# A change to a kernel

A Trainium2 kernel in raw Bass. Each change is traced through the code before it is run; then its result is given, and at the end why.

## The inputs

From the reference program:

~~~python
D_MODEL = 1024
BATCH = 1
SEQ = 256
DEPTH = 1
DEC_BATCH = 8
DEC_SEQ = 8
PAST_LEN = 2048
PAGE_SIZE = 128
RET_HEADS = 4
RET_DK = 128
RET_DV = 256
RET_QK = RET_HEADS * RET_DK
RET_V = RET_HEADS * RET_DV
ROPE_BASE = 10000.0
SSM_INNER = 2 * D_MODEL
SSM_HEADDIM = 64
SSM_HEADS = SSM_INNER // SSM_HEADDIM
SSM_GROUPS = 4
SSM_DSTATE = 128
CONV_WIDTH = 4
CONV_DIM = SSM_INNER + 2 * SSM_GROUPS * SSM_DSTATE
DT_MIN = 0.001
DT_MAX = 0.1
CHUNK = 128
N_EXPERTS = 32
TOP_K = 4
D_FF = D_MODEL
SWIGLU_LIMIT = 7.0
SWIGLU_ALPHA = 1.702
MOE_BLOCK = 128
EPS = 1e-6
IN_PROJ_DIM = 2 * RET_QK + 2 * RET_V + SSM_INNER + CONV_DIM + SSM_HEADS + 2 * D_MODEL
kernel_name = 'retnet_mamba2_gptoss_hybrid_step'
~~~

The reference program's inputs, by name, type and shape:

~~~text
x_prompt: float32 [1, 256, 1024]
x_sample: float32 [8, 8, 1024]
state_ret: float32 [1, 8, 4, 128, 256]
state_ssm: float32 [1, 8, 32, 64, 128]
state_conv: float32 [1, 8, 3, 3072]
norm_mix: float32 [1, 1024]
w_in: float32 [1, 1024, 10272]
ret_norm: float32 [1, 4, 256]
w_out_ret: float32 [1, 1024, 1024]
conv_w: float32 [1, 4, 3072]
conv_b: float32 [1, 3072]
dt_bias: float32 [1, 32]
a_log: float32 [1, 32]
d_skip: float32 [1, 32]
ssm_norm: float32 [1, 2048]
w_out_ssm: float32 [1, 2048, 1024]
w_out: float32 [1, 1024, 1024]
norm_ffn: float32 [1, 1024]
w_router: float32 [1, 1024, 32]
b_router: float32 [1, 32]
w_gate_up: float32 [1, 32, 1024, 2048]
b_gate_up: float32 [1, 32, 2048]
w_down: float32 [1, 32, 1024, 1024]
b_down: float32 [1, 32, 1024]
norm_final: float32 [1024]
~~~

## The kernel

This version passes the check below. Parts that the changes do not touch are left out, as marked.

~~~python
from contextlib import ExitStack, contextmanager
import math
import numpy as np
import concourse.bass as bass
from concourse import mybir
F32 = mybir.dt.float32
BF16 = mybir.dt.bfloat16
I32 = mybir.dt.int32
U32 = mybir.dt.uint32
ALU = mybir.AluOpType
ACT = mybir.ActivationFunctionType
AX = mybir.AxisListType
P = 128
D_MODEL = 1024
SEQ, DEC_BATCH, DEC_SEQ, PAST_LEN = 256, 8, 8, 2048
TOKENS = SEQ + DEC_BATCH * DEC_SEQ
TILES = 3
ROWS = (128, 128, 64)
# ... lines 19 to 22 left out
SSM_HEADS, HEADDIM, GROUPS, DSTATE = 32, 64, 4, 128
# ... lines 24 to 27 left out
TAPS = 4
N_EXPERTS, TOP_K, D_FF = 32, 4, 1024
# ... lines 30 to 32 left out
CH = 512
# ... lines 34 to 37 left out
LANES = 64
PAIRS = DEC_BATCH // 2
HS = PAIRS * DEC_SEQ
MAX_OVER = 20
# ... lines 42 to 44 left out
SLOTS = 9
SLOT = 4096
PHYS = (6, 7, 2, 3, 4, 5, 0, 1, 8)
CHUNKS = 6
# ... lines 49 to 53 left out
def constants():
# ... lines 55 to 57 left out
    same = js // DEC_SEQ == is_ // DEC_SEQ
# ... lines 59 to 61 left out
    def rows(a):
        out = np.zeros((P, a.shape[1]), f)
        out[:a.shape[0]] = a
        return out
# ... lines 66 to 71 left out
    parts = {
# ... lines 73 to 94 left out
        "experts": np.tile(np.arange(N_EXPERTS)[None], (P, 1)),
# ... lines 96 to 102 left out
        "lanes": np.tile(np.arange(LANES)[None], (P, 1)),
# ... lines 104 to 114 left out
        self.eng, self.sem, self.n, self.at = eng, sem, 0, 0
    def link(self, ins):
        ins.then_inc(self.sem, 1)
        self.n += 1
        self.eng.wait_ge(self.sem, self.at + self.n)
# ... lines 120 to 131 left out
def program(nc, x_all, cst, parc, rowp, norm_final, w_in, w_out_ret, w_out_ssm, w_out, w_router,
# ... lines 133 to 135 left out
    with ExitStack() as ctx:
        def sb(name, shape, dt=F32):
            return ctx.enter_context(nc.sbuf_tensor(name, shape, dt))
        def sem(name):
            return ctx.enter_context(nc.semaphore(name))
        CST = sb("CST", [P, CW])
        X = sb("X", [P, TILES, D_MODEL])
        PARC = sb("PARC", [P, 24 * TAPS + 24 + 16 + 8 + 8 + 8 + 24 * 24 + 8])
# ... lines 144 to 146 left out
        ARENA = sb("ARENA", [P, 38912])
        TEMPS = sb("TEMPS", [P, 4608])
        SMALL = sb("SMALL", [P, 1472])
        def const(name, width, r=P, start=0):
            return CST[0:r, C[name] + start:C[name] + start + width]
# ... lines 152 to 168 left out
        def region(a, n):
            return ARENA[:, a:a + n]
# ... lines 171 to 217 left out
        RMS = small(32)
# ... lines 219 to 229 left out
        PS = [ctx.enter_context(nc.psum_tensor(f"PS{n}", [P, 512], F32)) for n in range(8)]
# ... lines 231 to 409 left out
        def tensor_mixer(pe):
# ... lines 411 to 445 left out
            for k in range(KT):
                part = slice(SSM_HEADS * (k % 4), SSM_HEADS * (k % 4 + 1))
                mm = pe.matmul(PS[3][part, 0:TOKENS], WDT[:, k, :], HT[:, k, :], start=(k < 4), stop=(k >= 4),
                               tile_position=(0, SSM_HEADS * (k % 4)))
# ... lines 450 to 471 left out
            def turned_sums():
                pe.wait_ge(turn_evac, turns_to("x", 11))
                for t in range(TILES):
                    r = ROWS[t]
                    for n in range(3):
                        mm = pe.matmul(PS[7][SSM_HEADS * n:SSM_HEADS * (n + 1), TOK0[t]:TOK0[t] + r], DTA[0:r, t, :],
                                       const("upto_s" if t == 2 else "upto", r, r), start=True, stop=True,
                                       tile_position=(0, SSM_HEADS * n))
# ... lines 480 to 595 left out
            def retain_sample():
                pe.wait_ge(score_ready, 3)
                for half in range(2):
                    for h in range(RET_HEADS):
                        mm = pe.matmul(CROSS_RET[HS * h:HS * (h + 1), RET_DV * half:RET_DV * (half + 1)],
# ... lines 601 to 603 left out
                                       skip_group_check=True)
# ... lines 605 to 633 left out
            def cross(p):
                pe.wait_ge(masks_ready, 2 * p + 1)
                for half in range(2):
# ... lines 637 to 639 left out
                    for g in range(GROUPS):
                        pe.matmul(CROSS_SSM[half][HS * g:HS * (g + 1), :], CTM[p % 2][:, g, tok],
                                  SSM_IN[at][:, GW * g:GW * (g + 1)], start=(p == 0), stop=(p == PAIRS - 1),
                                  tile_position=(0, HS * g), skip_group_check=True)
                    for h in range(RET_HEADS):
                        mm = pe.matmul(CROSS_RET[HS * h:HS * (h + 1), RET_DV * half:RET_DV * (half + 1)],
                                       QTM[p % 2][:, h, tok], RET_IN[at][:, RET_DV * h:RET_DV * (h + 1)],
                                       start=False, stop=(p == PAIRS - 1), tile_position=(0, HS * h),
                                       skip_group_check=True)
                    mm.then_inc(cross_mm, 1)
            def update(p, n):
# ... lines 651 to 657 left out
                for e, h in enumerate(heads_of):
                    for half in range(2):
                        tok = slice(HS * half, HS * (half + 1))
                        if u < 4:
                            mm = pe.matmul(banks[half][:, :], BM[tok, P * u:P * (u + 1)],
                                           XEND[tok, GW * u:GW * (u + 1)], start=True, stop=True,
                                           tile_position=(HS * half, 0))
# ... lines 665 to 765 left out
        def scalar_mixer(act):
# ... lines 767 to 782 left out
            with act.Fori(0, 3) as j:
                for s in range(2):
                    for m in range(4):
# ... lines 786 to 790 left out
                        act.activation(
                            raw[:, PROMPT_RAW + 1:RAW].rearrange("p (b i) -> p b i", b=DEC_BATCH)[:, :, TAPS - 1:],
                            PS[4 * s + m][:, SAMPLE].rearrange("p (b i) -> p b i", b=DEC_BATCH),
                            ACT.Copy).then_inc(raw_ready, 1)
# ... lines 795 to 799 left out
            for place, (kind, i) in enumerate(BESIDE_QKV):
                if kind in ("x", "b", "qk"):
# ... lines 802 to 812 left out
                    act.activation(dst, src, ACT.Copy).then_inc(turn_evac, 1)
# ... lines 814 to 854 left out
            act.activation(RMS[:, 4:12], RMS[:, 4:12], ACT.Sqrt).then_inc(deviation, 1)
# ... lines 856 to 888 left out
            act.activation(RMS[:, 12:16], RMS[:, 12:16], ACT.Sqrt).then_inc(deviation, 1)
            def gate_out(i):
                act.wait_ge(gate_mm, i + 1)
                act.activation(SG[:, i, :], GATE_BANKS[i % 8][:, 0:TOKENS], ACT.Sigmoid).then_inc(gate_evac, 1)
# ... lines 893 to 905 left out
            act.activation(RMS[:, 16:28], RMS[:, 16:28], ACT.Sqrt).then_inc(deviation, 1)
# ... lines 907 to 915 left out
        def vector_mixer(dve, chain):
            dve.sem_inc(conv_done, 8)
            dve.memset(RMS, 1.0).then_inc(rms_init, 1)
# ... lines 919 to 954 left out
            dve.tensor_copy(DT_PARTS, PS[3][:, 0:TOKENS]).then_inc(dt_copied, 1)
# ... lines 956 to 1005 left out
            dve.tensor_scalar(ONE_HEAD[0:96, :], const("experts", SSM_HEADS, 96), const("mod32", 1, 96), None,
                              ALU.is_equal)
# ... lines 1008 to 1034 left out
            def weigh(u):
# ... lines 1036 to 1040 left out
                dve.tensor_tensor(v, v, cb.unsqueeze(1).to_broadcast([r, HPG, r]), ALU.mult).then_inc(wts_ready, 1)
            def spread(ap):
                return heads(ap, HPG, HEADDIM)
# ... lines 1044 to 1166 left out
            for n in range(8):
                dve.wait_ge(oa_mm, n + 1)
                dve.tensor_tensor(SG[:, n, :], SG[:, n, :], PS[n][:, 0:TOKENS], ALU.mult).then_inc(oa_evac, 1)
# ... lines 1170 to 1191 left out
            dve.tensor_copy(UPTO16[:, 0:P], const("before", P))
            dve.tensor_copy(UPTO16[:, P:2 * P], const("ones", P)).then_inc(wr_ready, 1)
# ... lines 1194 to 1201 left out
        def pool_mixer(pool, chain):
# ... lines 1203 to 1259 left out
            for p in range(PAIRS - 1):
                if p >= 1:
                    pool.wait_ge(cross_mm, 2 * p)
                masks_across(p + 1)
# ... lines 1264 to 1270 stand in the diff
        L4 = region(38336, 320)
        IN_LANE = region(36864, 384).bitcast(BF16).rearrange("p (n c) -> p n c", c=LANES)
        IN_COL = region(37248, 192).bitcast(BF16).rearrange("p (n c) -> p n c", c=N_EXPERTS)
        IN_TOKEN = region(37440, 192).bitcast(BF16).rearrange("p (n c) -> p n c", c=N_EXPERTS)
# ... lines 1275 to 1287 stand in the diff
        def temp(n):
            nonlocal o
            o += n
            assert o <= 2848
            return TEMPS[:, o - n:o]
        def tiles(ap, n):
            return ap.rearrange("p (t n) -> p t n", n=n)
        TOP8 = tiles(temp(24), 8)
# ... lines 1296 to 1298 left out
        TAKEN = tiles(temp(48).bitcast(BF16), 32)
# ... lines 1300 to 1321 left out
        SELECT_OF = temp(N_EXPERTS // 2).bitcast(BF16)
        SELB = temp(LANES // 2).bitcast(BF16)
        FOUND, HIGH, EMPTY, AT = (temp(N_EXPERTS) for _ in range(4))
        TOKEN_F = temp(N_EXPERTS)
        GATE_OF = temp(N_EXPERTS)
        TOKEN = temp(N_EXPERTS).bitcast(I32)
        LOOP_TOKEN_F = temp(LOOP_COLS)
        LOOP_GATE_OF = temp(LOOP_COLS)
# ... lines 1330 to 1336 stand in the diff
        s_slot = [sem(f"slot_{n}_in") for n in range(SLOTS)]
# ... lines 1338 to 1347 stand in the diff
            def __init__(self, part):
                self.gathered, self.x_turned, self.x_ready = (
                    sem(part + "gathered"), sem(part + "x_turned"), sem(part + "x_ready"))
                self.slot_used, self.glu_ready, self.lin_ready, self.silu_ready = (
                    sem(part + "slot_used"), sem(part + "glu_ready"), sem(part + "lin_ready"),
                    sem(part + "silu_ready"))
                self.act_ready, self.act_turned, self.actt_ready = (
                    sem(part + "act_ready"), sem(part + "act_turned"), sem(part + "actt_ready"))
                self.y_ready, self.spread_ready, self.spread_mm = (
                    sem(part + "y_ready"), sem(part + "spread_ready"), sem(part + "spread_mm"))
        loop, line = Steps("loop_"), Steps("line_")
        select_ready = sem("select_ready")
        end_mm, end_squares, end_var, end_dev, out_ready = (
            sem("end_mm"), sem("end_squares"), sem("end_variance"), sem("end_deviation"), sem("out_ready"))
        index_set, index_seen = sem("index_set"), sem("index_seen")
        ACC = PS[0:5]
        G_BANK, L_BANK, Y_BANK = PS[5], PS[6], PS[7]
        LAST = N_EXPERTS - 1
        EARLY = 16
        ON_LINE = [0] + list(range(2, N_EXPERTS))
        AFTER_LOOP = ON_LINE[EARLY]
        EARLY_CHUNKS, LATE_CHUNKS = CHUNKS * EARLY, CHUNKS * (N_EXPERTS - 2 - EARLY)
# ... lines 1370 to 1373 left out
        def place(e):
            return ON_LINE.index(e) + 1
# ... lines 1376 to 1413 left out
        def sync_experts(sp):
            def load_of(c, up, down, slot, done):
                if c < 4:
                    sp.dma_start(up_slot(slot), up_rows(up, c)).then_inc(done, 16)
                else:
                    sp.dma_start(down_slot(slot), down_rows(down, c - 4)).then_inc(done, 16)
            def load(late, chunk):
                slot = slot_of(late, chunk)
                for e in ON_LINE:
# ... lines 1423 to 1428 left out
                    if down <= chunk < down + 2:
                        to, rows = down_slot(slot), down_rows(w_down[e], chunk - down)
                        if e == LAST and chunk == down + 1:
                            sp.dma_start(to[:, 0:2, :], rows[:, 0:2, :]).then_inc(s_slot[slot], 16)
                            sp.dma_start(to[:, 2:4, :], rows[:, 2:4, :]).then_inc(s_last, 16)
                        else:
                            sp.dma_start(to, rows).then_inc(s_slot[slot], 16)
# ... lines 1436 to 1442 left out
            for n in range(CHUNKS, SLOTS - 1):
                sp.wait_ge(out_mm, 3 * (n - CHUNKS + 1))
                load(False, n)
            sp.wait_ge(h2_ready, TILES)
            sp.dma_start(h2_dram[0:SEQ, :].rearrange("(t p) d -> p t d", p=P), H2[:, 0:2, :]).then_inc(s_h2, 16)
            sp.dma_start(h2_dram[SAMPLE, :], H2[0:NS, 2, :]).then_inc(s_h2, 16)
            sp.wait_ge(s_h2, 32)
            sp.wait_ge(l4_mm, 1)
            sp.wait_ge(bias_ready, 1)
            load(False, SLOTS - 1)
# ... lines 1453 to 1461 stand in the diff
            for n in range(SLOTS - CHUNKS):
                sp.wait_ge(line.slot_used, EARLY_CHUNKS + CHUNKS - SLOTS + 1 + n)
                load(True, n)
            sp.wait_ge(loop_ready, 1)
            n_loop = sp.value_load(N_LOOP[0:1, 0:1], min_val=1, max_val=1 + MAX_OVER)
            with sp.Fori(0, n_loop) as j:
# ... lines 1468 to 1470 left out
                for c in range(CHUNKS):
                    sp.wait_ge(loop.slot_used, j * CHUNKS + (c + 1))
                    load_of(c, up, down, LOOP_SLOTS[c], s_loop[c])
# ... lines 1474 to 1479 stand in the diff
                sp.dma_start(y_out[TOK0[t]:TOK0[t] + r, :], OUT[0:r, t, :]).then_inc(s_y, 16)
            sp.wait_ge(s_y, 16 * TILES)
        def tensor_experts(pe):
            ident = const("ident", P)
            def logits(ks, first):
                for k in ks:
                    part = slice(N_EXPERTS * (k % 4), N_EXPERTS * (k % 4 + 1))
                    mm = pe.matmul(PS[7][part, 0:TOKENS], WR[:, k, :], H2T[:, k, :], start=first, stop=not first,
                                   tile_position=(0, N_EXPERTS * (k % 4)))
# ... lines 1489 to 1505 left out
            pe.wait_ge(taken_ready, 1)
            for t in range(TILES):
                for s in range(t + 1):
                    lhs = UPTO16[0:ROWS[s], 0:P] if s == t else UPTO16[0:ROWS[s], P:2 * P]
                    mm = pe.matmul(PS[7][:, 32 * t:32 * t + 32], lhs, TAKEN[0:ROWS[s], s, :],
                                   start=(s == 0), stop=(s == t))
            mm.then_inc(rank_mm, 1)
            for s in range(TILES):
# ... lines 1514 to 1527 stand in the diff
            def lists(out, of):
                for n in range(TILES * TOP_K):
                    r = ROWS[n // TOP_K]
                    for h in range(2):
                        mm = pe.matmul(out[LANES * h:LANES * (h + 1), :], IN_LANE[0:r, n, :], of[0:r, n, :],
                                       start=(n == 0), stop=(n == TILES * TOP_K - 1), tile_position=(0, LANES * h))
                return mm
            def turn(src, bank, done):
                by_row = src.rearrange("p (c q) -> p q c", q=4)
                for q in range(4):
                    mm = pe.transpose(quads(bank)[:, q, :], by_row[:, q, :], ident)
                mm.then_inc(done, 1)
# ... lines 1540 to 1543 left out
            def up_part(slot, c, done):
                for q in range(2):
                    x = XTE[:, 2 * (c % 2) + q, c // 2, :]
                    for bank, at in ((G_BANK, 0), (L_BANK, D_FF)):
                        for h in range(2):
                            mm = pe.matmul(bank[LANES * h:LANES * (h + 1), :], x,
                                           up_slot(slot)[:, q, at + CH * h:at + CH * (h + 1)], start=False,
                                           stop=(c == 3 and q == 1), tile_position=(0, LANES * h))
                mm.then_inc(done, 1)
            def down_part(slot, c, done, rest=None):
                for q in range(4):
                    if q == 2 and rest is not None:
                        pe.wait_ge(rest, 16)
                    for h in range(2):
                        mm = pe.matmul(Y_BANK[LANES * h:LANES * (h + 1), :], ACTT[:, q, c, :],
# ... lines 1559 to 1583 stand in the diff
                    pe.wait_ge(s_loop[c], n_loop * 16 + 16)
                    return LOOP_SLOTS[c]
                late, up_at, down_at = parts_of(e)
# ... lines 1587 to 1589 left out
            def up(e, between=None):
                if e >= 2:
                    pe.wait_ge(line.actt_ready, place(e) - 1)
                bias(G_BANK, one_hot(e), 0)
                pe.wait_ge(line.x_ready, place(e))
                bias(L_BANK, one_hot(e), D_FF)
                for c in range(4):
                    up_part(wait_chunk(e, c), c, line.slot_used)
                    if between is not None:
                        between(c)
            def down(e):
                pe.wait_ge(line.actt_ready, place(e))
                if e >= 2:
                    pe.wait_ge(line.y_ready, place(e) - 1)
                bias(Y_BANK, one_hot(e), 2 * D_FF)
                for c in range(2):
                    down_part(wait_chunk(e, 4 + c), c, line.slot_used, s_last if e == LAST and c == 1 else None)
# ... lines 1607 to 1618 stand in the diff
                    lists(LISTS[:, 0:N_EXPERTS], IN_TOKEN).then_inc(lists_mm, 1)
                if c == 3:
                    pe.wait_ge(late_ready, 1)
                    lists(LISTS[:, GATES_AT:GATES_AT + LATE_COLS], LATE).then_inc(lists_mm, 1)
            def run(experts, beside=()):
                for i, e in enumerate(experts):
                    up(e, beside[i] if i < len(beside) else None)
                    if i >= 1:
# ... lines 1627 to 1647 stand in the diff
                bias(L_BANK, SELB[0:96, :], D_FF)
                for c in range(4):
                    pe.wait_ge(s_loop[c], j * 16 + 16)
                    up_part(LOOP_SLOTS[c], c, loop.slot_used)
                bias(Y_BANK, SELB[0:96, :], 2 * D_FF)
                pe.wait_ge(loop.act_ready, j + 1)
                turn(ACTB, G_BANK, loop.act_turned)
                pe.wait_ge(loop.actt_ready, j + 1)
                for c in range(2):
                    pe.wait_ge(s_loop[4 + c], j * 16 + 16)
                    down_part(LOOP_SLOTS[4 + c], c, loop.slot_used)
                pe.wait_ge(loop.y_ready, j + 1)
                pe.wait_ge(loop.spread_ready, j + 1)
# ... lines 1661 to 1672 stand in the diff
                    at = 152 + 4 * h + n
                    act.dma_start(PARC[32 * n:32 * n + 32, 736 + 4 * h:740 + 4 * h],
                                  parc[:, at:at + 1].rearrange("(b q) o -> b (q o)", q=4),
                                  allow_slow_non_contiguous=True).then_inc(s_rows, 16)
            act.wait_ge(turn2_evac, 18)
            for n in range(3):
                rows = slice(32 * n, 32 * n + 32)
                act.dma_start(BIAS_F32[rows, 0:2 * D_FF], b_gate_up).then_inc(s_bias, 16)
                act.dma_start(BIAS_F32[rows, 2 * D_FF:3 * D_FF], b_down).then_inc(s_bias, 16)
            for t in range(TILES):
# ... lines 1683 to 1685 left out
                act.activation(SQ[0:r, :], X[0:r, t, :], ACT.Square,
                               accum_out=RMS[0:r, 28 + t:29 + t]).then_inc(squares, 1)
            act.wait_ge(variance, 5)
            act.activation(RMS[:, 28:31], RMS[:, 28:31], ACT.Sqrt).then_inc(deviation, 1)
            act.wait_ge(rms_done, 1)
            for t in range(TILES):
                r = ROWS[t]
                act.activation(H2[0:r, t, :], X[0:r, t, :], ACT.Copy,
# ... lines 1694 to 1701 stand in the diff
                act.activation(ACTT, halves(G_BANK), ACT.Copy, scale=1.0 / ALPHA).then_inc(of.actt_ready, 1)
            def y_block(of):
                act.activation(YB, Y_BANK[:, :], ACT.Copy).then_inc(of.y_ready, 1)
            def y_out_of(e):
                act.wait_ge(line.slot_used, down_done(e))
                if place(e) >= 2:
                    act.wait_ge(line.spread_mm, place(e) - 1)
                y_block(line)
            def line_of(experts):
                for i, e in enumerate(experts):
                    act.wait_ge(line.glu_ready, place(e))
# ... lines 1713 to 1722 stand in the diff
            with act.Fori(0, n_loop) as j:
                act.wait_ge(loop.glu_ready, j + 1)
                silu(loop)
                act.wait_ge(loop.act_turned, j + 1)
                act_out(loop)
                act.wait_ge(loop.slot_used, j * CHUNKS + 6)
                y_block(loop)
                act.wait_ge(loop.spread_mm, j + 1)
# ... lines 1731 to 1736 left out
            for t in range(TILES):
                r = ROWS[t]
                for h in range(2):
                    act.wait_ge(end_mm, 2 * t + h + 1 if t < 2 else 5)
                    src = ACC[2 * t + h][:, :] if t < 2 else ACC[4][NS * h:NS * (h + 1), :]
                    act.activation(SINK[2 * t + h][0:r, :], src, ACT.Square,
                                   accum_out=RMS[0:r, 2 * t + h:2 * t + h + 1]).then_inc(end_squares, 1)
                if t >= 1:
                    act.wait_ge(end_var, t)
                    act.activation(RMS[:, 7 + t:8 + t], RMS[:, 7 + t:8 + t], ACT.Sqrt).then_inc(end_dev, 1)
            act.wait_ge(end_var, TILES)
            act.activation(RMS[:, 10:11], RMS[:, 10:11], ACT.Sqrt).then_inc(end_dev, 1)
        def vector_experts(dve, chain):
            v = RMS[:, 28:31]
            dve.wait_ge(squares, 30)
            dve.tensor_scalar(v, v, 1.0 / D_MODEL, EPS, ALU.mult, ALU.add).then_inc(variance, 1)
            dve.memset(EXPERT_F[:, 0:1], 1.0)
            dve.memset(EXPERT_F[:, 1 + MAX_OVER:], float(N_EXPERTS))
            dve.tensor_scalar(SELECT_OF[0:96, :], const("experts", N_EXPERTS, 96), const("mod32", 1, 96), None,
                              ALU.is_equal)
# ... lines 1757 to 1759 left out
            dve.tensor_copy(L4, PS[7][:, 0:TOKENS]).then_inc(h2t_ready, 1)
# ... lines 1761 to 1776 left out
            chain.link(dve.tensor_tensor(CHOSEN, const("experts", N_EXPERTS).unsqueeze(1).to_broadcast(
                [P, choices, N_EXPERTS]), heads(IDX, choices, N_EXPERTS), ALU.is_equal))
            by_choice = CHOSEN.rearrange("p (t k) e -> p t k e", k=TOP_K)
            with nc.allow_low_precision(reason="sums are zero or one"):
                dve.tensor_reduce(TAKEN, CHOSEN.rearrange("p (t k) e -> p t e k", k=TOP_K), AX.X,
                                  ALU.add).then_inc(taken_ready, 1)
# ... lines 1783 to 1786 left out
            dve.wait_ge(taken_ready, 1)
            chain.link(dve.tensor_tensor(SCALE_FIRST, TAKEN[:, :, 0], RMS[:, 28:31], ALU.mult))
            dve.wait_ge(rank_mm, 1)
            for t in range(TILES):
# ... lines 1791 to 1802 stand in the diff
            chain.link(dve.tensor_reduce(DIV, PASSED, AX.X, ALU.add))
            dve.scalar_tensor_tensor(LANE, DIV, -float(LANES), RANK, ALU.mult, ALU.add)
            chain.link(dve.scalar_tensor_tensor(COL, DIV, 1000.0, IDX, ALU.mult, ALU.add))
            chain.link(dve.tensor_tensor(IN_COL, const("experts", N_EXPERTS).unsqueeze(1).to_broadcast(
                [P, choices, N_EXPERTS]), heads(COL, choices, N_EXPERTS), ALU.is_equal))
            dve.tensor_tensor(IN_TOKEN.rearrange("p (t k) c -> p t (k c)", k=TOP_K),
                              IN_COL.rearrange("p (t k) c -> p t (k c)", k=TOP_K),
                              heads(const("token", TILES), TILES, TOP_K * N_EXPERTS), ALU.mult)
            dve.tensor_tensor(IN_LANE, const("lanes", LANES).unsqueeze(1).to_broadcast([P, choices, LANES]),
                              heads(LANE, choices, LANES), ALU.is_equal).then_inc(places_ready, 1)
            def decode(src, token_f, token, n):
                dve.tensor_scalar(HIGH[:, 0:n], src, 1.0 / 512.0, float(SEQ), ALU.mult, ALU.add)
                chain.link(dve.tensor_scalar(EMPTY[:, 0:n], src, 0.0, NOWHERE, ALU.is_equal, ALU.mult))
                chain.link(dve.tensor_tensor(FOUND[:, 0:n], src, HIGH[:, 0:n], ALU.min))
                chain.link(dve.scalar_tensor_tensor(token_f, FOUND[:, 0:n], -1.0, EMPTY[:, 0:n], ALU.add, ALU.add))
# ... lines 1818 to 1823 stand in the diff
            dve.wait_ge(gate_exp, 1)
            chain.link(dve.tensor_reduce(GSUM, GATE.rearrange("p (t k) -> p t k", k=TOP_K), AX.X, ALU.add))
            chain.link(dve.reciprocal(GSUM, GSUM))
            by_tile = GATE.rearrange("p (t k) -> p t k", k=TOP_K)
# ... lines 1828 to 1833 stand in the diff
            chain.link(dve.tensor_tensor(GATE_LEFT, GATE_LEFT, GATE_PART[1], ALU.subtract))
            chain.link(dve.tensor_copy(GATE_PART[2], GATE_LEFT))
# ... lines 1836 to 1838 left out
            chain.link(dve.tensor_scalar(OVER_OF, COUNT, float(LANES), None, ALU.is_gt))
            for n in range(2, -(-TOKENS // LANES)):
                chain.link(dve.scalar_tensor_tensor(OVER_OF, COUNT, float(LANES * n), OVER_OF, ALU.is_gt, ALU.add))
# ... lines 1842 to 1851 left out
            chain.link(dve.tensor_tensor(IN_LOOP, const("experts", LOOP_COLS).unsqueeze(1).to_broadcast(
                [P, choices, LOOP_COLS]), heads(COL_LOOP, choices, LOOP_COLS), ALU.is_equal))
# ... lines 1854 to 1869 left out
            def x_out(of):
                dve.tensor_tensor(XTE, halves(L_BANK), x_weight(), ALU.mult).then_inc(of.x_ready, 1)
            def limits(of, done):
                dve.tensor_scalar(GLU, G_BANK[:, :], LIMIT, None, ALU.min).then_inc(of.glu_ready, 1)
                dve.tensor_scalar(LIN, L_BANK[:, :], LIMIT, -LIMIT, ALU.min, ALU.max).then_inc(of.lin_ready, 1)
                dve.wait_ge(of.lin_ready, done)
                dve.wait_ge(of.silu_ready, done)
                dve.scalar_tensor_tensor(ACTB, LIN, 1.0, SILU, ALU.add, ALU.mult).then_inc(of.act_ready, 1)
            def spread_of(of, s, token, gate):
                dve.tensor_scalar(SPREAD[s], const("iota", 3 * P), token, gate, ALU.is_equal,
                                  ALU.mult).then_inc(of.spread_ready, 1)
            def line_of(experts):
                for e in experts:
                    n = place(e)
                    dve.wait_ge(line.x_turned, n)
                    x_out(line)
# ... lines 1886 to 1891 stand in the diff
            limits(line, 1)
            dve.wait_ge(line.x_turned, 2)
            x_out(line)
            dve.wait_ge(lists_mm, 2)
# ... lines 1896 to 1901 left out
                chain.link(dve.tensor_tensor(LOOP_GATE_OF, LOOP_GATE_OF, LISTS[:, at:at + LOOP_COLS], ALU.add))
            decode(LISTS[:, LOOP_AT:LOOP_AT + LOOP_COLS], LOOP_TOKEN_F, LOOP_TOKEN, LOOP_COLS).then_inc(loop_ready, 1)
# ... lines 1904 to 1909 stand in the diff
            n_loop = dve.value_load(N_LOOP[0:1, 0:1], min_val=1, max_val=1 + MAX_OVER)
            with dve.Fori(0, n_loop) as j:
                dve.tensor_copy(SELB[0:96, :],
                                SELECT[0:96, bass.ds(j, 1)].to_broadcast([96, LANES])).then_inc(select_ready, 1)
                dve.wait_ge(loop.x_turned, j + 1)
                x_out(loop)
                spread_of(loop, 0, LOOP_TOKEN_F[:, bass.ds(j, 1)], LOOP_GATE_OF[:, bass.ds(j, 1)])
                dve.wait_ge(loop.slot_used, j * CHUNKS + 4)
                limits(loop, j + 1)
                dve.wait_ge(loop.spread_mm, j + 1)
            line_of(ON_LINE[EARLY:])
            dve.wait_ge(s_nf, 16)
# ... lines 1922 to 1935 left out
        def pool_experts(pool, chain):
# ... lines 1937 to 1939 left out
            for n in range(1, 3):
# ... lines 1941 to 1944 left out
                for m in range(n, 3):
                    ins = pool.tensor_copy(BIAS[parts[m], :], BIAS_F32[parts[m], :])
# ... lines 1947 to 1968 stand in the diff
                pool.wait_ge(loop.x_turned, j + 1)
# ... lines 1970 to 1982 stand in the diff
            sync_mixer(sp)
            sync_experts(sp)
        @block.tensor
# ... lines 1986 to 2061 left out
~~~

## The check

Each version is built for the chip and then run in the instruction-level simulator with its race detector on. The run must end, and the outputs must be finite and agree with the reference within bounds. A version can fail by a data race, a semaphore race, a deadlock, NaN or inf, wrong values, a read of memory that it has not written, or a refusal by the build. The simulator fills memory that was never written with NaN and refuses most reads of bytes that still belong to an earlier tile.

## Change 1, to the kernel above

~~~diff
--- before.py
+++ after.py
@@ -1264,7 +1264,8 @@
                 pool.wait_ge(upd_mm, 12 * (p + 1))
                 masks_update(p + 1)
         RING = [region(SLOT * PHYS[n], SLOT) for n in range(SLOTS)]
-        FIRST_X, FIRST_XG = SMALL[:, 32:544], PS[5]
+        NF_SLOT = CHUNKS * N_EXPERTS % SLOTS
+        FIRST_XG = PS[5]
         H2 = region(32768, 3072).rearrange("p (t n) -> p t n", t=TILES)
         BIAS_F32 = region(35584, 3072)
         BIAS = TEMPS[:, 3072:4608].bitcast(BF16)
@@ -1275,13 +1276,15 @@
         LATE = region(37632, 6 * LATE_COLS).bitcast(BF16).rearrange("p (n c) -> p n c", c=LATE_COLS)
         IN_LOOP = region(38752, 6 * LOOP_COLS).bitcast(BF16).rearrange("p (n c) -> p n c", c=LOOP_COLS)
         DONE = CST[:, C["mask"]:C["k_decay"]]
-        CMP = DONE[:, 0:MAX_OVER * N_EXPERTS].rearrange("p (b e) -> p b e", e=N_EXPERTS)
-        ROWS_OF = X[:, :, :].rearrange("p t n -> p (t n)")
-        XG, ACTB, GLU, LIN = (ROWS_OF[:, 512 * n:512 * (n + 1)] for n in range(4))
-        XTE, ACTT = (ROWS_OF[:, 512 * n:512 * (n + 1)].rearrange("p (q h n) -> p q h n", q=4, h=2) for n in (4, 5))
-        YB, SILU = DONE[:, 0:512], DONE[:, 1280:1792]
-        SPREAD = [DONE[:, 512 + 384 * s:896 + 384 * s] for s in range(2)]
-        NF = region(36864, 1024)
+        CMP = PARC[:, 0:MAX_OVER * N_EXPERTS].rearrange("p (b e) -> p b e", e=N_EXPERTS)
+        XG = SMALL[:, 32:544]
+        XTE, ACTT = (DONE[:, 512 * n:512 * (n + 1)].rearrange("p (q h n) -> p q h n", q=4, h=2) for n in range(2))
+        GLU, LIN = DONE[:, 1024:1536], DONE[:, 1536:2048]
+        SILU, ACTB = GLU, LIN
+        YB = region(36864, 512)
+        SPREAD = [region(37376 + 384 * s, 384) for s in range(2)]
+        LOOP_XG = region(38144, 512)
+        NF = region(SLOT * PHYS[NF_SLOT], 1024)
         OUT = region(0, 3072).rearrange("p (t n) -> p t n", t=TILES)
         SINK = [region(4096 + 512 * n, 512) for n in range(6)]
         o = 0
@@ -1330,7 +1333,9 @@
         LOOP_TOKEN = temp(LOOP_COLS).bitcast(I32)
         GATHER_AT = temp(1).bitcast(I32)
         SCALE_FIRST = temp(TILES)
-        IN_FIRST = temp(TILES * LANES).rearrange("p (t n) -> p t n", t=TILES)
+        PLACE_OF = temp(TILES * N_EXPERTS).rearrange("p (t e) -> p t e", t=TILES)
+        PICK = [DONE[:, 2048:2048 + TILES * LANES].rearrange("p (t n) -> p t n", t=TILES),
+                temp(TILES * LANES).rearrange("p (t n) -> p t n", t=TILES)]
         h2_dram = nc.dram_tensor("normalized_rows", (TOKENS, D_MODEL), F32).ap()
         s_bias, s_nf, s_h2, s_rows = sem("biases_in"), sem("norm_final_in"), sem("h2_out"), sem("norm_rows_in")
         s_loop = [sem(f"loop_{n}_in") for n in range(CHUNKS)]
@@ -1338,10 +1343,10 @@
         s_last = sem("last_half_in")
         s_y = sem("y_out_done")
         h2_ready, l4_mm, logits_mm, rms_done = sem("h2_ready"), sem("l4_mm"), sem("logits_mm"), sem("rms_done")
-        taken_ready, rank_mm, first_mm, places_ready, lists_mm, lists_ready = (
-            sem("taken_ready"), sem("rank_mm"), sem("first_mm"), sem("places_ready"), sem("lists_mm"),
+        taken_ready, rank_mm, rows_mm, places_ready, lists_mm, lists_ready = (
+            sem("taken_ready"), sem("rank_mm"), sem("rows_mm"), sem("places_ready"), sem("lists_mm"),
             sem("lists_ready"))
-        first_ready, xg_clear = sem("first_ready"), sem("xg_clear")
+        pick_ready, xg_clear = sem("pick_ready"), sem("xg_clear")
         late_ready, loop_ready = sem("late_ready"), sem("loop_ready")
         gate_arg, gate_exp = sem("gate_arg"), sem("gate_exp")
         class Steps:
@@ -1453,9 +1458,6 @@
             for n in range(SLOTS, EARLY_CHUNKS):
                 sp.wait_ge(line.slot_used, n - SLOTS + 1)
                 load(False, n)
-                if n == 2 * SLOTS:
-                    sp.wait_ge(lists_mm, 2)
-                    sp.dma_start(NF, norm_final.to_broadcast([P, D_MODEL])).then_inc(s_nf, 16)
             for c in range(CHUNKS):
                 sp.wait_ge(line.slot_used, EARLY_CHUNKS - SLOTS + c + 1)
                 load_of(c, w_gate_up[1], w_down[1], LOOP_SLOTS[c], s_loop[c])
@@ -1474,6 +1476,8 @@
             for n in range(SLOTS - CHUNKS, LATE_CHUNKS):
                 sp.wait_ge(line.slot_used, EARLY_CHUNKS + CHUNKS - SLOTS + 1 + n)
                 load(True, n)
+            sp.wait_ge(line.slot_used, EARLY_CHUNKS + CHUNKS - SLOTS + 1 + LATE_CHUNKS)
+            sp.dma_start(NF, norm_final.to_broadcast([P, D_MODEL])).then_inc(s_nf, 16)
             for t in range(TILES):
                 r = ROWS[t]
                 sp.wait_ge(out_ready, t + 1)
@@ -1514,14 +1518,16 @@
                 mm = pe.matmul(PS[6][:, 128:160], UPTO16[0:ROWS[s], P:2 * P], TAKEN[0:ROWS[s], s, :],
                                start=(s == 0), stop=(s == TILES - 1))
             mm.then_inc(rank_mm, 1)
-            pe.wait_ge(first_ready, 1)
-            for t in range(TILES):
-                r = ROWS[t]
-                for h in range(2):
-                    mm = pe.matmul(FIRST_XG[LANES * h:LANES * (h + 1), :], IN_FIRST[0:r, t, :],
-                                   X[0:r, t, CH * h:CH * (h + 1)], start=(t == 0), stop=(t == TILES - 1),
-                                   tile_position=(0, LANES * h))
-            mm.then_inc(first_mm, 1)
+            def rows(n, bank):
+                pe.wait_ge(pick_ready, n)
+                for t in range(TILES):
+                    r = ROWS[t]
+                    for h in range(2):
+                        mm = pe.matmul(bank[LANES * h:LANES * (h + 1), :], PICK[n % 2][0:r, t, :],
+                                       X[0:r, t, CH * h:CH * (h + 1)], start=(t == 0), stop=(t == TILES - 1),
+                                       tile_position=(0, LANES * h))
+                mm.then_inc(rows_mm, 1)
+            rows(1, FIRST_XG)
             for h in range(2):
                 pe.matmul(ACC[4][NS * h:NS * (h + 1), :], const("ident", NS, NS),
                           X[0:NS, 2, CH * h:CH * (h + 1)], start=True, stop=True, tile_position=(0, NS * h))
@@ -1559,25 +1565,28 @@
                                        down_slot(slot)[:, q, CH * h:CH * (h + 1)], start=False,
                                        stop=(c == 1 and q == 3), tile_position=(0, LANES * h))
                 mm.then_inc(done, 1)
-            def spread(s, done=None):
+            def spread_tile(s, t, done=None):
+                for h in range(2):
+                    part = slice(LANES * h, LANES * (h + 1))
+                    mm = pe.matmul(ACC[2 * t + h][:, :], SPREAD[s][part, P * t:P * (t + 1)], YB[part, :],
+                                   start=False, stop=True, skip_group_check=True)
+                    if done is not None:
+                        mm.then_inc(done, 1)
+            def spread_last(s):
+                return pe.matmul(ACC[4][:, :], SPREAD[s][:, 2 * P:3 * P], YB, start=False, stop=True,
+                                 skip_group_check=True)
+            def spread(s):
                 for t in range(2):
-                    for h in range(2):
-                        rows = slice(LANES * h, LANES * (h + 1))
-                        mm = pe.matmul(ACC[2 * t + h][:, :], SPREAD[s][rows, P * t:P * (t + 1)], YB[rows, :],
-                                       start=False, stop=True, skip_group_check=True)
-                        if done is not None:
-                            mm.then_inc(done, 1)
-                mm = pe.matmul(ACC[4][:, :], SPREAD[s][:, 2 * P:3 * P], YB, start=False, stop=True,
-                               skip_group_check=True)
-                if done is not None:
-                    mm.then_inc(done, 1)
-                return mm
+                    spread_tile(s, t)
+                return spread_last(s)
             def one_hot(e):
                 return SELECT_OF[0:96, e:e + 1].to_broadcast([96, LANES])
+            def next_rows(e):
+                n = place(e)
+                pe.wait_ge(line.lin_ready, n - 1)
+                rows(n, L_BANK)
             def turn_next_x(e):
-                n = place(e)
-                pe.wait_ge(line.gathered, 16 * (n - 1))
-                pe.wait_ge(line.lin_ready, n - 1)
+                pe.wait_ge(line.gathered, place(e))
                 turn(XG, L_BANK, line.x_turned)
             def wait_chunk(e, c):
                 if e == AFTER_LOOP:
@@ -1607,12 +1616,13 @@
             def turn_act(e):
                 pe.wait_ge(line.act_ready, place(e))
                 turn(ACTB, G_BANK, line.act_turned)
-            def combine(e, done=None):
+            def combine_begin(e, done=None):
                 pe.wait_ge(line.y_ready, place(e))
                 pe.wait_ge(line.spread_ready, place(e))
-                mm = spread(place(e) % 2, done)
-                if done is None:
-                    mm.then_inc(line.spread_mm, 1)
+                spread_tile(place(e) % 2, 0, done)
+            def combine_rest(e, done=None):
+                spread_tile(place(e) % 2, 1, done)
+                spread_last(place(e) % 2).then_inc(line.spread_mm if done is None else done, 1)
             def beside_first(c):
                 if c == 0:
                     pe.wait_ge(places_ready, 1)
@@ -1627,21 +1637,28 @@
                         if i == 1 and beside:
                             pe.wait_ge(loop_ready, 1)
                         down(experts[i - 1])
+                    if i < len(experts) - 1:
+                        next_rows(experts[i + 1])
                     turn_act(e)
+                    combined = place(e) not in (1, EARLY + 1)
+                    if combined:
+                        combine_begin(ON_LINE[place(e) - 2])
                     if i < len(experts) - 1:
                         turn_next_x(experts[i + 1])
-                    if place(e) not in (1, EARLY + 1):
-                        combine(ON_LINE[place(e) - 2])
+                    if combined:
+                        combine_rest(ON_LINE[place(e) - 2])
             pe.wait_ge(bias_ready, 1)
-            pe.wait_ge(first_ready, 2)
-            turn(FIRST_X, L_BANK, line.x_turned)
+            turn_next_x(ON_LINE[0])
             run(ON_LINE[0:EARLY], (beside_first,))
             down(ON_LINE[EARLY - 1])
-            combine(ON_LINE[EARLY - 1])
+            next_rows(AFTER_LOOP)
+            combine_begin(ON_LINE[EARLY - 1])
+            combine_rest(ON_LINE[EARLY - 1])
+            pe.wait_ge(line.gathered, EARLY + 1)
             n_loop = pe.value_load(N_LOOP[0:1, 0:1], min_val=1, max_val=1 + MAX_OVER)
             with pe.Fori(0, n_loop) as j:
                 pe.wait_ge(loop.gathered, j * 16 + 16)
-                turn(XG, L_BANK, loop.x_turned)
+                turn(LOOP_XG, L_BANK, loop.x_turned)
                 pe.wait_ge(select_ready, j + 1)
                 bias(G_BANK, SELB[0:96, :], 0)
                 pe.wait_ge(loop.x_ready, j + 1)
@@ -1661,12 +1678,14 @@
                 spread(0).then_inc(loop.spread_mm, 1)
             turn_next_x(AFTER_LOOP)
             up(AFTER_LOOP)
+            next_rows(ON_LINE[EARLY + 1])
             turn_act(AFTER_LOOP)
             turn_next_x(ON_LINE[EARLY + 1])
             down(AFTER_LOOP)
             run(ON_LINE[EARLY + 1:])
             down(LAST)
-            combine(LAST, end_mm)
+            combine_begin(LAST, end_mm)
+            combine_rest(LAST, end_mm)
         def scalar_experts(act):
             for h in range(2):
                 for n in range(4):
@@ -1694,8 +1713,10 @@
                                scale=RMS[0:r, 28 + t:29 + t]).then_inc(h2_ready, 1)
             act.wait_ge(gate_arg, 1)
             act.activation(GATE, GATE, ACT.Exp).then_inc(gate_exp, 1)
-            act.wait_ge(first_mm, 1)
-            act.activation(FIRST_X, FIRST_XG[:, :], ACT.Copy).then_inc(first_ready, 1)
+            def rows_of(n, bank):
+                act.wait_ge(rows_mm, n)
+                act.activation(XG, bank[:, :], ACT.Copy).then_inc(line.gathered, 1)
+            rows_of(1, FIRST_XG)
             def silu(of):
                 act.activation(SILU, GLU, ACT.Silu, scale=ALPHA).then_inc(of.silu_ready, 1)
             def act_out(of):
@@ -1713,10 +1734,13 @@
                     silu(line)
                     if i >= 1:
                         y_out_of(experts[i - 1])
+                    if place(e) != EARLY and e != LAST:
+                        rows_of(place(e) + 1, L_BANK)
                     act.wait_ge(line.act_turned, place(e))
                     act_out(line)
             line_of(ON_LINE[0:EARLY])
             y_out_of(ON_LINE[EARLY - 1])
+            rows_of(EARLY + 1, L_BANK)
             act.wait_ge(line.spread_mm, EARLY)
             act.wait_ge(loop_ready, 1)
             n_loop = act.value_load(N_LOOP[0:1, 0:1], min_val=1, max_val=1 + MAX_OVER)
@@ -1791,12 +1815,15 @@
                 if t == 2:
                     dve.wait_ge(rank_mm, 2)
                     dve.tensor_copy(COUNT, PS[6][:, 128:160])
-                ins = dve.tensor_scalar(IN_FIRST[:, t, :], const("lanes", LANES), PS[7][:, 32 * t:32 * t + 1],
+                ins = dve.tensor_scalar(PICK[1][:, t, :], const("lanes", LANES), PS[7][:, 32 * t:32 * t + 1],
                                         SCALE_FIRST[:, t:t + 1], ALU.is_equal, ALU.mult)
-            ins.then_inc(first_ready, 1)
+            ins.then_inc(pick_ready, 1)
             chain.link(dve.tensor_tensor(PICKED.rearrange("p (t k) e -> p t k e", k=TOP_K), by_choice,
                                          PS[7][:, 0:96].rearrange("p (t e) -> p t e", t=TILES).unsqueeze(2)
                                          .to_broadcast([P, TILES, TOP_K, N_EXPERTS]), ALU.mult))
+            chain.link(dve.scalar_tensor_tensor(PLACE_OF, PS[7][:, 0:96].rearrange("p (t e) -> p t e", t=TILES), 1.0,
+                                                TAKEN, ALU.add, ALU.mult))
+            dve.tensor_scalar(PLACE_OF, PLACE_OF, -1.0, None, ALU.add)
             chain.link(dve.tensor_reduce(RANK, PICKED, AX.X, ALU.add))
             chain.link(dve.tensor_tensor(PASSED, heads(RANK, choices, 4),
                                          const("steps", 4).unsqueeze(1).to_broadcast([P, choices, 4]), ALU.is_ge))
@@ -1818,6 +1845,11 @@
                 return dve.tensor_scalar(token, token_f, 2.0, const("half", 1), ALU.mult, ALU.add)
             def x_weight():
                 return norm_rows.unsqueeze(3).to_broadcast([P, 4, 2, LANES])
+            def pick(e):
+                for t in range(TILES):
+                    ins = dve.tensor_scalar(PICK[place(e) % 2][:, t, :], const("lanes", LANES), PLACE_OF[:, t, e:e + 1],
+                                            RMS[:, 28 + t:29 + t], ALU.is_equal, ALU.mult)
+                ins.then_inc(pick_ready, 1)
             dve.wait_ge(s_rows, 128)
             dve.wait_ge(line.x_turned, 1)
             dve.tensor_tensor(XTE, halves(L_BANK), x_weight(), ALU.mult).then_inc(line.x_ready, 1)
@@ -1828,6 +1860,7 @@
             chain.link(dve.tensor_tensor(by_tile, by_tile, heads(GSUM, TILES, TOP_K), ALU.mult))
             dve.wait_ge(lists_mm, 1)
             decode(LISTS[:, 0:N_EXPERTS], TOKEN_F, TOKEN, N_EXPERTS).then_inc(lists_ready, 1)
+            pick(ON_LINE[1])
             chain.link(dve.tensor_copy(GATE_PART[0], GATE))
             chain.link(dve.tensor_tensor(GATE_LEFT, GATE, GATE_PART[0], ALU.subtract))
             chain.link(dve.tensor_copy(GATE_PART[1], GATE_LEFT))
@@ -1886,6 +1919,8 @@
                     if n >= 3:
                         dve.wait_ge(line.spread_mm, n - 2)
                     spread_of(line, n % 2, TOKEN_F[:, e:e + 1], GATE_OF[:, e:e + 1])
+                    if e != LAST:
+                        pick(ON_LINE[n])
                     dve.wait_ge(line.slot_used, up_done(e))
                     limits(line, n)
             dve.wait_ge(line.slot_used, up_done(0))
@@ -1904,6 +1939,7 @@
             dve.wait_ge(loop_ready, 1)
             spread_of(line, 1, TOKEN_F[:, 0:1], GATE_OF[:, 0:1])
             spread_of(line, 0, TOKEN_F[:, 2:3], GATE_OF[:, 2:3])
+            pick(ON_LINE[2])
             dve.wait_ge(line.slot_used, up_done(2))
             limits(line, 2)
             line_of(ON_LINE[2:EARLY])
@@ -1947,22 +1983,15 @@
                 if n == 1:
                     chain.link(ins)
             ins.then_inc(bias_ready, 1)
-            def gather(of, index):
-                pool.indirect_dma_start(out=XG, out_offset=None, in_=h2_dram.rearrange("t (h n) -> (t h) n", h=2),
+            def gather(index):
+                pool.indirect_dma_start(out=LOOP_XG, out_offset=None, in_=h2_dram.rearrange("t (h n) -> (t h) n", h=2),
                                         in_offset=bass.IndirectOffsetOnAxis(ap=index, axis=0),
-                                        bounds_check=2 * TOKENS - 1, oob_is_err=False).then_inc(of.gathered, 16)
-            pool.wait_ge(first_mm, 1)
-            pool.wait_ge(h2_ready, TILES)
-            pool.memset(XG, 0.0).then_inc(xg_clear, 1)
+                                        bounds_check=2 * TOKENS - 1, oob_is_err=False).then_inc(loop.gathered, 16)
             pool.wait_ge(s_h2, 32)
+            pool.wait_ge(line.x_turned, EARLY)
+            pool.memset(LOOP_XG, 0.0).then_inc(xg_clear, 1)
             pool.wait_ge(xg_clear, 1)
-            pool.wait_ge(lists_ready, 1)
-            for e in ON_LINE[1:EARLY]:
-                if place(e) >= 3:
-                    pool.wait_ge(line.x_turned, place(e) - 1)
-                gather(line, TOKEN[:, e:e + 1])
-            pool.wait_ge(line.x_turned, EARLY)
-            gather(loop, TOKEN[:, 1:2])
+            gather(TOKEN[:, 1:2])
             pool.wait_ge(loop_ready, 1)
             n_loop = pool.value_load(N_LOOP[0:1, 0:1], min_val=1, max_val=1 + MAX_OVER)
             with pool.Fori(0, n_loop) as j:
@@ -1970,13 +1999,9 @@
                 pool.tensor_copy(GATHER_AT, LOOP_TOKEN[:, bass.ds(j + 1, 1)]).then_inc(index_set, 1)
                 pool.wait_ge(index_set, j + 1)
                 pool.sem_inc(index_seen, 1)
-                gather(loop, GATHER_AT)
+                gather(GATHER_AT)
             pool.wait_ge(loop.gathered, n_loop * 16 + 16)
             pool.sem_inc(index_seen, 1)
-            for e in ON_LINE[EARLY:]:
-                if place(e) > EARLY + 1:
-                    pool.wait_ge(line.x_turned, place(e) - 1)
-                gather(line, TOKEN[:, e:e + 1])
         block = ctx.enter_context(nc.Block())
         @block.sync
         def _(sp):
~~~

### Trace

1. The hunks, in order.
 - Layout: `NF_SLOT = CHUNKS * N_EXPERTS % SLOTS` is new. FIRST_X goes, and FIRST_XG stays on PS[5]. CMP moves to PARC, XG to SMALL 32:544, and XTE, ACTT, GLU and LIN to DONE. SILU and ACTB become aliases of GLU and LIN. YB, SPREAD and LOOP_XG move to ARENA 36864 up to 38656. NF moves into a ring slot.
 - Temps: PLACE_OF (96) is added. PICK is a pair: DONE 2048:2240, and a temp of IN_FIRST's size.
 - Semaphores: rows_mm and pick_ready replace first_mm and first_ready.
 - sync: the NF load moves from `n == 2 * SLOTS` to after the last `load(True, n)`.
 - tensor: `rows(n, bank)` gathers rows by matmul, spread is split by tile, and next_rows, combine_begin and combine_rest are new.
 - scalar: `rows_of` copies a bank to XG and increments line.gathered by 1.
 - vector: PLACE_OF and `pick(e)` are new.
 - pool: only the loop's expert still uses the indirect DMA, now into LOOP_XG.

2. Can the temps and DONE hold the new names? PLACE_OF adds 96 columns under `assert o <= 2848`, and DONE must reach 2240. The lines for the other temps and for the constant widths are left out, so neither total can be formed.

3. CMP takes 20*32 = 640 columns of PARC. PARC is 96+24+16+8+8+8+576+8 = 744 wide, and the norm rows land at 736:744. 640 is below 736, so they do not meet.

4. In-place SILU and ACTB. `limits` writes GLU and LIN, and Silu turns GLU into itself. Vector then waits for `of.silu_ready` and writes ACTB over LIN element for element. The next write of LIN must follow PE's transpose of ACTB. It waits for `line.slot_used, up_done(e)`, whose matmuls come after turn_act of the previous expert. The Trainium skill's TensorE page states that matmuls complete in program order. This closes.

5. PICK pair. Place 1 uses PICK[1] and place 2 uses PICK[0]; place 3 uses PICK[1] again after `dve.wait_ge(line.x_turned, 2)`, and rows(1) precedes that turn. At a middle trip, n=10, pick of place 11 writes PICK[1] after x_turned 10, while rows(9) was its last reader. At n=16, pick of place 17 is produced before the loop. At n=17, place 18 writes PICK[0], last read by rows(16). At n=30, place 31 is produced, and `if e != LAST` stops there. The counts reach 31 on each side.

6. PLACE_OF values. (rank+1)*taken-1 is -1 for a token not taken, which no lane equals. A rank of 64 or more also matches no lane, so that token is left to the loop. One input is from PSUM and one from SBUF, which is legal on VectorE. The last subtraction has no link of its own, but linked instructions follow it before `pick`. PS[7] is read before places_ready, which PE awaits before the lists.

7. L_BANK (PS[6]). next_rows waits for `line.lin_ready, n - 1` before writing. Scalar copies after rows_mm n, and turn_next_x waits for line.gathered n before writing the bank again. In the gap at the loop, `pe.wait_ge(line.gathered, EARLY + 1)` stands before turn(LOOP_XG, L_BANK). After the loop, the trip's loop.act_ready wait has covered the vector read. FIRST_XG in PS[5] is read before gathered 1, which turn_next_x(0) awaits before any G_BANK bias. COUNT is read from PS[6] before pick_ready 1.

8. Could the new order deadlock? For place n, PE runs up(n), down(n-1), rows(n+1), turn_act(n), combine_begin(n-1), turn_x(n+1), combine_rest(n-1). Scalar runs silu(n), y_out(n-1), rows_of(n+1), act_out(n). y_out(n-1) needs spread_mm n-2, given one trip earlier. Vector at n+1 needs x_turned n+1 and then spread_mm n-1, which PE gives without needing vector again. At place 16 scalar skips rows_of in the loop and does it after y_out_of; PE's next_rows(AFTER_LOOP) also follows down(16). No cycle. end_mm counts 2, 4, 5, as scalar expects.

9. YB, SPREAD and LOOP_XG lie over IN_LANE, IN_COL, IN_TOKEN and LATE. SPREAD is first written after `dve.wait_ge(lists_mm, 2)`. YB is first written after down of expert 0, which PE issues after both lists. LOOP_XG is cleared after x_turned 16. All these readers are finished. TOKEN for the pool gather is ordered by lists_ready's write, then the later pick_ready, then PE, then x_turned 16. Closed.

10. The NF load. Is its slot free at its wait? The slot order follows from the waits. Early chunk n uses slot n % 9. LOOP_SLOTS are loaded at slot_used 88 to 93, freeing chunks 87 to 92, which are slots 6, 7, 8, 0, 1, 2. `load(True, n)` for n = 0, 1, 2 waits for 94, 95, 96, which frees chunks 93 to 95: slots 3, 4, 5. AFTER_LOOP consumes sequence numbers 96 to 101 in slots 6, 7, 8, 0, 1, 2. For n=3 the wait is 97, so it takes slot 6. Late chunk n is thus sequence 102+n in slot (102+n) % 9. The body of slot_of is left out, but these waits fit that mapping.

11. LATE_CHUNKS = 6*(32-2-16) = 84, so the line holds 96+6+84 = 186 chunks: 31 experts, because expert 1 goes through the loop on another semaphore. The new wait is 96+6-9+1+84 = 178. It shows sequence 177 consumed, and 177 % 9 = 6. The wait frees slot 6.

12. NF_SLOT = 6*32 % 9 = 192 % 9 = 3, because it counts 32 experts. PHYS[3] = 3, so NF is ARENA 12288 to 13312. Slot 3's last use is sequence 183, late chunk 81, LAST's fourth up chunk. Its load was issued after slot_used 94+81 = 175, and PE consumes it only with slot_used 184. The NF DMA starts at 178, six chunks too early.

13. Could something else order them? On sync, `load(True, 81)` precedes NF with no wait on s_slot[3] between. The Trainium skill's DMA page says that two DMAs on one queue are not ordered and that only the completion semaphore orders them. So two writes to 12288 up to 13312 are unordered. PE's `up_part` for c=3 of LAST also reads those columns between 178 and 184 with nothing holding NF back. Vector's `s_nf` wait comes later and orders only the final use.

14. Does the size of NF avoid the read? up_slot for a chunk covers q=0,1 with 2048 columns each, the slot's whole 4096. NF's first 1024 columns are its gate weights for q=0. Overlap is certain on every schedule. Both OUT (0 to 3072) and SINK (4096 to 7168) lie in slots 6 and 7, which agrees with LAST occupying slots 0 to 5.

15. Weighing. Pick, bank and alias changes close with matching counts. The fault is NF in slot 3 under a wait that frees slot 6: an unordered DMA write against the weight load's write and PE's read. The race detector should report it before any output is compared; otherwise wrong weights for expert 31 would follow. The unseen space totals are a smaller risk. The forecast is a data race.

Verdict before the run: it fails with a data race (chance of passing: 5 in 100).

### Result

The version failed with a data race.

~~~text
RaceCondition: Single-core race (core 0)
WRITE(ARENA) without proper synchronization with prior op WRITE(ARENA) that updates slot_3_in to 336, but this WRITE only waited on slot_3_in >= 320. Both are SDMA packets (numbered per (queue, engine) ring, over the whole run, in the order their producers registered them): prior is packets on HWDGE queue of SP (qSPDynamicHW) engines 0,1,2,3,4,5,6,7,8,9,10,11,12,13,14,15 (#280 on engine 0); current is packets on HWDGE queue of SP (qSPDynamicHW) engines 0,1,2,3,4,5,6,7,8,9,10,11,12,13,14,15 (#284 on engine 0): same ring (engine 0), but no packet from #280 up to (not including) #284 carries DMB  [cut]
Prior Instruction I-676 :  SP DMACopy wait:S[line_slot_used]>=175 out=[dt.float32@ARENA_set+12288:[[38912, 128], [1, 4096]]] in=[dt.float32@in_w_down_set+31981568:[[4096, 128], [1, 4096]]] queue=qSPDynamicHW mode=Copy oob_is_err=True cce_op=AluOpType.bypass single_packet=False ant_dge_precooked=True  update:S[slot_3_in]+=16
Current Instruction I-683 :  SP DMACopy wait:S[line_slot_used]>=178 out=[dt.float32@ARENA_set+12288:[[38912, 128], [1, 1024]]] in=[dt.float32@in_norm_final_set:[[0, 128], [1, 1024]]] queue=qSPDynamicHW mode=Copy oob_is_err=True cce_op=AluOpType.bypass single_packet=False ant_dge_precooked=True  update:S[norm_final_in]+=16
~~~

## Trying a fix

Steps 11 to 13 found it: I-683 writes `NF` at 12288 after `line_slot_used` 178, beside I-676's 4096-column load of slot 3, issued at 175, whose `slot_3_in` 336 was not awaited. With `NF` left in slot 3, the repair must await consumption of chunk 183, thus 184, or `CHUNKS * N_EXPERTS - SLOTS + 1`, matching `NF_SLOT`.

~~~diff
--- before.py
+++ after.py
@@ -1477,5 +1477,5 @@
                 sp.wait_ge(line.slot_used, EARLY_CHUNKS + CHUNKS - SLOTS + 1 + n)
                 load(True, n)
-            sp.wait_ge(line.slot_used, EARLY_CHUNKS + CHUNKS - SLOTS + 1 + LATE_CHUNKS)
+            sp.wait_ge(line.slot_used, CHUNKS * N_EXPERTS - SLOTS + 1)
             sp.dma_start(NF, norm_final.to_broadcast([P, D_MODEL])).then_inc(s_nf, 16)
             for t in range(TILES):
~~~

PE reaches 184 only after its wait for slot 3's last load and its matmuls on that slot, so both the write and the read precede `NF`. The line still gives 186 increments, and no step up to 184 needs `s_nf`, so no cycle appears. Slot 3 stays clear of `OUT` and `SINK`, which moving to the start of slot 6 would not. The remaining risk is a fault in the tail or in the output values that this race hid. Chance of passing: 88 in 100.

The patched version passed the check.

The run confirms that 184 closes the race and that nothing behind it failed; the patched version was not run on a chip. It cures the fault in slot 3. The `NF` load may now start with two chunks unconsumed instead of eight.

## Why change 1 failed

The deciding rule is on the Trainium skill's DMA page: sharing a queue does not put one copy's write after an earlier copy's write, and the earlier data is known to have landed only once its completion semaphore has its full count. A wait on a consumer that has itself awaited that semaphore serves as well, which is what 184 does. In the starting kernel NF was `region(36864, 1024)`, outside the ring, so no weight load could meet it. A chip could be harmed too (not run): if the norm row lands over the weights before PE reads chunk 183, expert 30's weights are corrupt, and if the weight copy lands last, the norm row is.

The trace in hindsight. The forecast was right, on the true cause; step 12's arithmetic with step 13's missing wait decided it.

Step 12, "LAST's fourth up chunk", is false: `run` consumes `up(LAST)` as chunks 178 to 181 and expert 30's `down` as 182 and 183, so chunk 183 is the second down chunk of expert 30. I-676 reads `w_down` at 31981568 = 30.5 * 1048576.

Step 13, "PE's `up_part` for c=3 of LAST", is false: the reader is `down_part` with c=1 of expert 30.

Step 14, "gate weights for q=0", is false: they are down weights. Its "LAST occupying slots 0 to 5" is false: LAST uses 7, 8, 0, 1, 4 and 5.

Step 15, "wrong weights for expert 31", should say expert 30.

Step 10 rested on the left-out body of `slot_of`; the message confirms slot 3. Step 2's unseen space totals are settled by the patched version, which keeps those sizes and passed.

To carry over. When a buffer is moved into a slot of a weight ring, find that slot's last load and last read, and check that the new write waits for both. The line holds 186 chunks, not the 192 of `CHUNKS * N_EXPERTS`; the patched wait is right because 192 - 9 = 183 is the last chunk that slot 3 holds.
